# A change to a kernel

A Trainium2 kernel in raw Bass. Each change is traced through the code before it is run; then its result is given, and at the end why.

## The inputs

From the reference program:

~~~python
D_MODEL = 2048
BATCH = 1
SEQ = 256
DEPTH = 1
CHUNK = 64
N_META = 16
Q_BLOCK = 128
N_BRANCH = 2
BRANCH_WIDTH = D_MODEL // 2
HD_A = 128
H_A = BRANCH_WIDTH // HD_A
KV_A = H_A // 2
ROT_A = HD_A // 4
H_IDX = D_MODEL // 128
D_IDX = 64
ROT_IDX = D_IDX // 4
TOPK_MAX = 256
DK_B = 128
H_B = BRANCH_WIDTH // DK_B
DV_B = BRANCH_WIDTH // H_B
ROPE_THETA = 500000.0
EPS = 1e-6
SPLIT_SIZES = (H_A * HD_A, KV_A * HD_A, KV_A * HD_A, BRANCH_WIDTH,
               H_IDX * D_IDX, D_IDX, H_IDX,
               H_B * DK_B, H_B * DK_B, H_B * DV_B, BRANCH_WIDTH,
               N_BRANCH * D_MODEL)
N_IN = sum(SPLIT_SIZES)
GRID_W = 64
CTX_LEN = 256
D_MIX = D_MODEL
HEAD_DIM = 128
NA_WIDTH = D_MIX // 2
NA_HEADS = NA_WIDTH // HEAD_DIM
NA_KH = 8
NA_KW = 16
FN_WIDTH = D_MIX // 4
FN_GROUPS = 4
FN_GROUP_DIM = FN_WIDTH // FN_GROUPS
HY_WIDTH = D_MIX - NA_WIDTH - FN_WIDTH
HY_ORDER = 2
HY_BANDS = 16
HY_EMB = 1 + 2 * HY_BANDS
HY_FILTER_HIDDEN = 64
HY_FAST_DECAY = 0.3
def setup_inputs(seed=0):
    out = dict(first_inputs(seed))
    for name, value in second_inputs(seed + 1).items():
        if name != "x":
            out[name + "_2"] = value
    return out
def setup_inputs(seed=0):
    import zlib
    import numpy as np
    out = dict(_drawn_inputs(seed))
    spreads = {}
    factors = {'hgrn_lb_logits': 8.0,
     'norm_g': 4.465,
     'q_norm_g': 8.0,
     'k_norm_g': 8.0,
     'idx_k_norm_g': 8.0,
     'hgrn_out_norm_g': 21.387,
     'norm1_g_2': 39.354,
     'norm2_g_2': 38.294,
     'na_rpb_2': 200.0,
     'hy_conv_b_2': 200.0,
     'hy_b1_2': 8.0,
     'hy_b2_2': 8.0,
     'hy_freq_2': 8.0,
     'hy_bias_2': 37.088,
     'mix_norm_g_2': 200.0,
     'ffn_conv_b_2': 54.655,
     'final_norm_g_2': 20.584}
    for name, (base, spread) in spreads.items():
        noise = np.random.default_rng([zlib.crc32(name.encode()), seed]).standard_normal(out[name].shape)
        drawn = base * np.exp(spread * noise) if base else spread * noise
        out[name] = jnp.asarray(drawn.astype(out[name].dtype))
    for name, factor in factors.items():
        out[name] = (out[name] * factor).astype(out[name].dtype)
    return out
~~~

## The kernel

This version passes the check below. Parts that the changes do not touch are left out, as marked.

~~~python
import concourse.bass as bass
from concourse import mybir
from contextlib import ExitStack
import numpy as np
D = 2048
KT = D // 128
SEQ = 256
META = 16
T = META + SEQ
TOPK = 64
EPS = 1e-6
NEG = -1e30
# ... lines 13 to 16 left out
RING = 4
MEM = 544
# ... lines 19 to 22 left out
V_QN, V_KN, V_ON, V_LB, V_FCB, V_FCW2 = 240, 241, 242, 243, 259, 303
V_FCW0, V_FCW1, V_IK, V_END = 347, 391, 435, 436
PHASES = [("FB", "Tall", 4), ("QB", "Tx", 4), ("IB", "Tall", 4), ("QI", "Tx", 4), ("K", "K", 1), ("KA", "Tall", 2),
          ("QA", "Tx", 4), ("VA", "Tall", 2), ("ZB", "Tx", 4), ("ZA", "Tx", 4), ("GA", "Tx", 8), ("GB", "Tx", 8),
          ("E", "BR", 8), ("F", "T", 8),
          ("G", "T", 4), ("H", "N2", 4), ("IH", "T", 6), ("IF", "T", 2), ("J", "N2", 4), ("IQ", "T", 8),
          ("OA", "T8", 8), ("OB", "T8", 8),
          ("L", "T", 44), ("M0", "DN", 11), ("M1", "DN", 11)]
U0, NU, UNITS, C0, CHUNK = {}, {}, [], [], []
for _n, _k, _c in PHASES:
    U0[_n] = len(UNITS)
    NU[_n] = _c
    for _i in range(_c):
        C0.append(len(CHUNK))
        CHUNK += [(len(UNITS), _q) for _q in range(2 if _k == "T8" else 4)]
        UNITS.append((_n, _k, _i))
# ... lines 39 to 44 stand in the diff
ADA_PE, ADA_AT, ADA_SLOT, ADA_HALF, ADA_SUM = 32, {}, {}, {}, {}
def ada_tile_at(u, off, sum_at=None):
    n = len(ADA_SLOT)
    pair = CHUNK[C0[u]:C0[u + 1]][-1][1] == 1
    ADA_AT[u + pair, 0 if pair else 1] = n
    ADA_SLOT[n] = C0[u] + off
    if n >= ADA_PE:
        ADA_HALF[C0[u] + off] = n, 0
        ADA_HALF[C0[u] + off + 1] = n, 1
        ADA_SUM[n] = (sum_at, sum_at + 1024) if isinstance(sum_at, int) else sum_at
for _u in range(1, 33):
    ada_tile_at(_u, -1)
for _n in ("GB", "E"):
    for _u in (0, 1, 2, 4, 5, 6):
        ada_tile_at(U0[_n] + _u, -2, 2048)
for _u in range(0, 8, 2):
    ada_tile_at(U0["F"] + _u, -2, 20480)
for _u in range(8):
    ada_tile_at(U0["G"] + _u, -2, 24320)
for _u in range(1, 8):
    ada_tile_at(U0["IH"] + _u, -2, 10240)
ada_tile_at(U0["J"], -2, 4096)
for _u in (2, 3):
    ada_tile_at(U0["J"] + _u, -2, 6144)
for _u in (1, 2, 3):
    ada_tile_at(U0["IQ"] + _u, -2, 8192)
for _u in (4, 5, 6, 7):
    ada_tile_at(U0["IQ"] + _u, -2, (21504, 20480))
for _u in range(0, 14, 2):
    ada_tile_at(U0["OA"] + _u, -2, (21504, 20480))
for _u in range(1, 32, 2):
    ada_tile_at(U0["L"] + _u, -2, 22528)
# ... lines 77 to 85 left out
for _u, (_n, _k, _i) in enumerate(UNITS):
    for _h in range((C0[_u + 1] - C0[_u]) // 2):
# ... lines 88 to 90 left out
        if (_u, _h) in ADA_AT:
            ENTRY["ada", ADA_AT[_u, _h]] = len(RELEASE)
            _n = ADA_AT[_u, _h]
# ... lines 94 to 98 left out
PL_AT, _k = {}, 0
# ... lines 100 to 118 left out
def evacuated(u, p):
    return (u - p) // 2 + 1 if u >= p else 0
def program(nc, A, out):
# ... lines 122 to 126 left out
    with ctx:
        top = [MEM]
        def at(name, shape, offset, dt=F32):
            return nc.alloc_sbuf_tensor_at(name, shape, dt, offset=4 * offset)
        def sb(name, shape, dt=F32):
            t = at(name, shape, top[0], dt)
            top[0] += -(-int(np.prod(shape[1:])) // 8) * 8
            return t
        sems = {}
        def S(name):
            if name not in sems:
                sems[name] = ctx.enter_context(nc.semaphore(name))
            return sems[name]
# ... lines 140 to 157 stand in the diff
        mean1 = sb("mean1", [128, 128])
        cols = sb("cols", [128, V_END])
        ptmp = sb("ptmp", [128, 2, T])
        stat = sb("stat", [128, 64])
        small = sb("small", [128, 128])
        modL = sb("modL", [128, 96])
        modC = sb("modC", [128, 32])
        gains = sb("gains", [128, 48])
        cst = sb("cst", [128, 16, 32])
        ones32 = sb("ones32", [128, 32])
        ps = [ctx.enter_context(nc.psum_tensor(f"ps{i}", [128, 512], F32)) for i in range(8)]
        def R(a, *shape):
            n = int(np.prod(shape))
            v = arena[:, a:a + n]
            return v.rearrange("p (a b) -> p a b", a=shape[0]) if len(shape) == 2 else v
        def RA(a, *shape):
            return R(21300 + a, *shape)
        def rx(v, n):
            return v.rearrange("p (a b) -> p a b", a=n)
# ... lines 177 to 179 left out
        q_b, z_b = R(0, 2048), R(0, 2048)
# ... lines 181 to 185 left out
        gates = R(4096, 2, 4096)
# ... lines 187 to 189 left out
        q_i, o_a = R(18576, 2048), R(18576, 2048)
        v_b = R(20624, 3, 1024)
        z_a = R(20624, 2048)
# ... lines 193 to 210 left out
        L, P, PT = R(13920, 2, T), R(14464, 4, T), R(15552, 2, 384)
        sqq = [R(15104, 512), R(15616, 512), R(27824, 512), R(14592, 512)]
        rq, rqs = small[:, 108:124], small[:, 72:88]
        x1T = R(0, KT, 256)
# ... lines 215 to 221 left out
        kcT = R(12288, 8 * 256)
# ... lines 223 to 233 left out
        fT, y2f = R(20480, 1024), R(20480, 2, 512)
# ... lines 235 to 243 left out
        qkT = R(4096, 16 * 256)
# ... lines 245 to 247 left out
        Uraw = R(25856, 48, 64)
        flip, kcol = R(28928, 128), R(29056, 64)
        scr_n = R(4096, 1024)
# ... lines 251 to 257 stand in the diff
        w_br = A["w_branch"].rearrange("l b (kt p) n -> p (l b kt) n", p=128)
        w_o = A["w_out"].rearrange("l (kt p) n -> p (l kt) n", p=128)
        w_ada = A["ada_w_2"].rearrange("l (kt p) n -> p (l kt) n", p=128)
# ... lines 261 to 264 left out
        def chunk_of(c):
            u, q = CHUNK[c]
            w = 576 if UNITS[u][1] == "K" else CW
            e = ENTRY["w", u, q // 2]
            return u, q, w, e, raw[e % RING][:, w * (q % 2):w * (q % 2) + w]
        def slots(first, last=None):
            last = last or first
            return range(START[first], C0[U0[last] + NU[last]])
        def wait_evacs(eng, u):
            for p in range(2):
                eng.wait_ge(S(f"gemm_free{p}"), evacuated(u, p))
# ... lines 276 to 291 left out
        def _(sp):
            sp.dma_start(cols[:, :], A["vecT"]).then_inc(S("vec_in"), 16)
# ... lines 294 to 301 left out
            def load(src, u, c, k0=0):
                for h in range((C0[u + 1] - C0[u]) // 2):
                    e = ENTRY["w", u, h]
                    slot_free(e)
                    dst = rx(raw[e % RING][:, :], 8)
                    if e == 0:
                        for k in (0, 4):
                            sp.dma_start(dst[:, k:k + 4, :], src[:, k:k + 4, c:c + UC]).then_inc(S("loaded0" if k else "first_in"), 16)
                            load_x(3 if k else 2)
                    else:
                        sp.dma_start(dst, src[:, k0 + 8 * h:k0 + 8 * h + 8, c:c + UC]).then_inc(S(f"loaded{e % RING}"), 16)
# ... lines 313 to 371 left out
            for i in range(4):
                load(w_in2, U0["G"] + i, 1024 + UC * i)
                if i == 1:
                    sp.wait_ge(S("pl_lo"), 32)
                    sp.wait_ge(S("ada_sum"), 1)
                    for dst, src in ((w3[0:64, :], A["hy_w3_2"].rearrange("a k n -> (a k) n")), (kF, A["k_F"]), (kG, A["k_G"]),
                                     (win, A["k_win"]), (bias_row[0:1, :], A["hy_bias_2"].rearrange("a b n -> a (b n)"))):
                        sp.dma_start(dst, src).then_inc(S("fil_in"), 16)
# ... lines 380 to 407 left out
            for i in range(44):
                load(w_up, U0["L"] + i, FF * (i % 2) + UC * (i // 2))
                if i == 4:
                    sp.wait_ge(S("mm"), START["L"])
# ... lines 412 to 424 left out
        def _(pool):
# ... lines 426 to 433 left out
        def _(act):
# ... lines 435 to 439 left out
            def chain(ins):
                n_chain[0] += 1
                ins.then_inc(S("act_chain"), 1)
                act.wait_ge(S("act_chain"), n_chain[0])
            def hi(c):
# ... lines 445 to 451 left out
                nc.scalar.activation(whi[c % 4][:, 0:w], src, ACT.Copy).then_inc(S("split_hi"), 1)
            def down_hi(u):
                i = u - U0["M0"]
                if i < 11:
                    wait_evacs(act, U0["L"] + min(4 * i + 3, 43))
                if i >= 2:
                    act.wait_ge(S("mm"), C0[u - 1])
                k = 4 * (u % 2)
                nc.scalar.activation(dhi[:, k:k + 4, :], rx(actT[:, 1024 * (i % 11):1024 * (i % 11) + 1024], 4), ACT.Copy)\
                    .then_inc(S("dn_hi"), 1)
# ... lines 462 to 471 stand in the diff
                for t in range(2):
                    c = nc.scalar.activation(dst[:, t, UC * i:UC * i + UC], ps[2 * p + t][:, 0:UC], ACT.Copy)
                c.then_inc(S(f"gemm_free{p}"), 1)
            def evacuate(u):
                name, _, i = UNITS[u]
                p = u % 2
                if name == "QB":
                    if i == 0:
                        act.wait_ge(S("pl_lo"), 16)
                    ev_T(u, q_b[:, 512 * i:512 * i + 512], 256)
                elif name in ("IB", "VA"):
                    k = 2 * i + (8 if name == "VA" else 0)
                    act.wait_ge(S("mm"), C0[u + 1])
# ... lines 485 to 490 left out
                    c.then_inc(S(f"gemm_free{p}"), 1)
                elif name == "QI":
                    ev_T(u, q_i[:, 512 * i:512 * i + 512], 256)
                elif name == "K":
                    act.wait_ge(S("mm"), C0[u + 1])
                    nc.scalar.activation(kiT[:, :], ps[2 * p][:, 0:T], ACT.Copy)
                    nc.scalar.activation(wiT[0:16, :], ps[2 * p + 1][0:16, 0:256], ACT.Copy).then_inc(S(f"gemm_free{p}"), 1)
                elif name == "KA":
                    ev_T(u, k_a[:, 2 * T * i:2 * T * i + 2 * T], T)
                elif name == "QA":
                    act.wait_ge(S("mm"), C0[u + 1])
# ... lines 502 to 505 left out
                    for h in range(2):
                        nc.scalar.activation(sqq[i][:, 256 * h:256 * h + 256], ps[2 * p + h][:, 0:256], ACT.Square).then_inc(S("x_sq"), 1)
                        c = nc.scalar.activation(q_a[:, 512 * i + 256 * h:512 * i + 256 * h + 256], ps[2 * p + h][:, 0:256], ACT.Copy,
                                                 scale=cols[:, V_QN:V_QN + 1])
                    c.then_inc(S(f"gemm_free{p}"), 1)
# ... lines 511 to 531 left out
                elif name == "IH":
                    if i >= 2:
                        act.wait_ge(S("hy_tp"), 2 * i - 2)
                    act.wait_ge(S("mm"), C0[u + 1])
                    for h in range(2):
                        j = 2 * i + h
                        nc.scalar.activation(cv[:, j % 4, :], ps[2 * p + h][:, 0:256], ACT.Identity,
                                             scale=cols[:, V_HCW + 12 + j:V_HCW + 13 + j], bias=cols[:, V_HCB + j:V_HCB + j + 1])\
                            .then_inc(S("cv_mid"), 1)
                elif name == "IF":
                    if i == 0:
                        act.wait_ge(S("fil"), 4)
                    ev_T(u, fT[:, 512 * i:512 * i + 512], 256)
                elif name == "IQ":
                    if i == 0:
                        act.wait_ge(S("ys"), 4)
                    if i == 1:
# ... lines 549 to 570 stand in the diff
                dst, k = (v_b, n) if n < 8 else (v_a, n - 8)
                act.wait_ge(S("vt_tp"), n + 1)
                nc.scalar.activation(dst[0:META, 0, 128 * k:128 * k + 128], ps[6][0:META, 0:128], ACT.Copy)
                nc.scalar.activation(dst[:, 1:3, 128 * k:128 * k + 128], rx(ps[6][:, 128:384], 2), ACT.Copy).then_inc(S("vt_tok"), 1)
            def slot(c):
                u, q = CHUNK[c]
                name, _, i = UNITS[u]
                if q == 0 and u + 1 < len(UNITS) and UNITS[u + 1][1] == "DN":
                    down_hi(u + 1)
# ... lines 580 to 589 stand in the diff
                        act.wait_ge(S("ada_mm"), CLOSE[k][1] + 1)
                    else:
                        act.wait_ge(S("ada_sum"), k - 1)
                    act.wait_ge(S("ada_tp"), k)
                    nc.scalar.activation(ada_rows[k], ps[7][:, :], ACT.Copy).then_inc(S("ada_copied"), 1)
            def silu(z):
                nc.scalar.activation(z, z, ACT.Silu).then_inc(S("z_silu"), 1)
            def recurrence(s):
# ... lines 598 to 600 left out
                if s == S_SIG:
                    wait_evacs(act, U0["FB"] + 3)
# ... lines 603 to 607 left out
                if s == S_QB:
                    wait_evacs(act, U0["QB"] + 3)
                    nc.scalar.activation(q_b, q_b, ACT.Silu).then_inc(S("hg_q"), 1)
# ... lines 611 to 617 left out
                if s == S_KD + 1:
                    act.wait_ge(S("kd_diff"), 1)
                    nc.scalar.activation(KD, KD, ACT.Exp, scale=-1.0).then_inc(S("kd_exp"), 1)
                h = s - S_KDT
                if 0 <= h < 8:
# ... lines 623 to 626 left out
                    nc.scalar.activation(KDT[:, h % 2, 128:256], ps[4 + h % 2][:, 128:256], ACT.Copy).then_inc(S("kd_t"), 1)
# ... lines 628 to 633 left out
                if 0 <= g < 4:
                    act.wait_ge(S("hg_mean"), g + 1)
                    nc.scalar.activation(ort[:, 512 * g:512 * g + 512], ps[6][:, :], ACT.Sqrt, bias=epsc).then_inc(S("hg_root"), 1)
# ... lines 637 to 641 left out
            def attention(s):
# ... lines 643 to 647 left out
                if 0 <= c < NNORM and not odd:
# ... lines 649 to 652 left out
                    nc.scalar.activation(rt[:, c % 2, 0:w], ps[4][:, 0:w], ACT.Sqrt, bias=epsc).then_inc(S("nk_root"), 1)
# ... lines 654 to 672 left out
                if 0 <= b < 16:
# ... lines 674 to 677 left out
                    nc.scalar.activation(PT[:, b % 2, 128:384], ps[6][:, 128:384], ACT.Copy).then_inc(S("at_pt"), 1)
                if s == S_Y:
                    wait_evacs(act, U0["ZB"] + 3)
                    silu(z_b)
                if s == S_Y + 1:
                    wait_evacs(act, U0["ZA"] + 3)
                    silu(z_a)
                q = s - S_Y - 2
                if 0 <= q < 4:
# ... lines 687 to 690 left out
                    nc.scalar.activation(y_hi[:, k:k + 4, :], rx(y, 4), ACT.Copy).then_inc(S("y_hi_set"), 1)
            def raw_planes(g):
                act.wait_ge(S(f"x_in{g}"), 16)
                for kt in range(4 * g, 4 * g + 4):
                    nc.scalar.activation(r_hi[:, kt, :], xT[:, kt, :], ACT.Copy, scale=cols[:, V_NG + kt:V_NG + kt + 1]).then_inc(S("raw_hi"), 1)
# ... lines 696 to 713 left out
            for i in range(2):
                nc.scalar.activation(cst[:, :, i], cols[:, V_C + 16 * i:V_C + 16 * i + 16], ACT.Silu).then_inc(S("cst_set"), 1)
            for c in slots("FB", "GB"):
                slot(c)
                u, q = CHUNK[c]
                if c == 3:
                    act.wait_ge(S("x_mean"), 1)
                    nc.scalar.activation(root0, ps[4][:, 0:T], ACT.Sqrt, scale=128.0 / D, bias=epsc).then_inc(S("x_root"), 1)
                for kt in PL_AT.get(c - 1, []):
                    act.wait_ge(S("pl_tmp"), kt + 1)
                    nc.scalar.activation(phi[:, kt, :], xT[:, kt, :], ACT.Copy).then_inc(S("pl_hi"), 1)
                if (u, q) in TURN_AT:
                    tokens_of(TURN_AT[u, q])
                if c == S_QN + 1:
                    act.wait_ge(S("x_mean"), 2)
                    nc.scalar.activation(rq, ps[6][:, 0:16], ACT.Sqrt, bias=epsc).then_inc(S("x_root"), 1)
                if u == U0["K"] + 1 and q == 0:
                    act.wait_ge(S("wi_tp"), 1)
# ... lines 732 to 738 stand in the diff
                    if g == 0:
                        act.wait_ge(S("x_in0"), 32)
                    if g >= 2:
                        act.wait_ge(S("sq_add"), g - 1)
                    nc.scalar.activation(rx(sq_c[:, min(g, 1), :], 4), ctxT[:, 4 * g:4 * g + 4, :], ACT.Square).then_inc(S("x_sq"), 1)
                if s == S_CQ + 8:
                    act.wait_ge(S("x_mean"), 3)
                    nc.scalar.activation(rootc, ps[4][:, 0:256], ACT.Sqrt, scale=128.0 / D, bias=epsc).then_inc(S("x_root"), 1)
                kt = s - S_CX
                if 0 <= kt < 16:
# ... lines 749 to 751 left out
                    nc.scalar.activation(c_hi[:, kt, :], ctxT[:, kt, :], ACT.Identity, bias=modC[:, kt:kt + 1]).then_inc(S("pl_hi"), 1)
            def squares(s, k, first, sqx, total):
                u, q = CHUNK[s]
                i = u - U0[first] - 1
                if q == 0 and 0 <= i < 8:
                    act.wait_ge(S(f"gemm_free{(u - 1) % 2}"), evacuated(u - 1, (u - 1) % 2))
# ... lines 758 to 760 left out
            def root(k, dst):
                act.wait_ge(S("res_mean"), k + 1)
                nc.scalar.activation(dst, ps[6][:, 0:256], ACT.Sqrt, scale=128.0 / D, bias=epsc).then_inc(S("res_root"), 1)
            def stream_hi(k, kt, shift):
                act.wait_ge(S("res_tmp"), 16 * k + kt + 1)
                nc.scalar.activation(phi[:, kt, 0:256], ptmp[:, kt % 2, 0:256], ACT.Identity, bias=shift).then_inc(S("res_hi"), 1)
            def filters(s):
                for i, (src, dst) in enumerate(((hid0, hid0), (hid, hid))):
                    if s == S_SIN + 2 + 4 * i:
                        act.wait_ge(S("sin_arg"), i + 1)
                        nc.scalar.activation(dst[0:64, :], src[0:64, :], ACT.Sin).then_inc(S("sin"), 1)
                for o in range(2):
                    m = s - S_FIL - 9 * o - 4
                    if 0 <= m < 4:
                        n = 4 * o + m
                        act.wait_ge(S("ks_m"), n + 1)
                        nc.scalar.activation(Ksp[o][:, m, :], ps[4 + m % 2][:, :], ACT.Copy).then_inc(S("ksp"), 1)
                    if m == 4:
                        act.wait_ge(S("ks_mm"), o + 1)
                        act.wait_ge(S("ksp"), 4 * o + 4)
                        nc.scalar.activation(Ksp[o][0:1, 2, :], ps[4][0:1, :], ACT.Copy).then_inc(S("nyq"), 1)
            def tokens_of_hyena(n):
# ... lines 783 to 785 left out
                nc.scalar.activation(u_tok[:, :, 128 * n:128 * n + 128], rx(ps[6][:, 0:256], 2), ACT.Copy).then_inc(S("hy_tok"), 1)
            def row_norm(i, src, n, scr):
# ... lines 788 to 790 left out
                nc.scalar.activation(stat[:, 20 + k:21 + k], stat[:, k:k + 1], ACT.Sqrt, scale=1.0 / n, bias=epsc).then_inc(S("row_root"), 1)
            def mixes(s):
# ... lines 793 to 806 left out
                if 0 <= t < 2:
                    act.wait_ge(S("fl_mm"), t + 1)
                    nc.scalar.activation(y2f[:, t, :], ps[6 + t][:, :], ACT.Copy).then_inc(S("fl_out"), 1)
# ... lines 810 to 817 left out
            def pair_hi(g, kt, dst, bank):
# ... lines 819 to 823 left out
                for j in range(2):
                    nc.scalar.activation(ptmp2[:, 256 * j:256 * j + 256], ps[bank][:, 256 * j:256 * j + 256], ACT.Copy,
                                         scale=cols[:, V_MIX + kt + j:V_MIX + kt + j + 1]).then_inc(S("mix_tmp"), 1)
                act.wait_ge(S("mix_tmp"), 2 * g + 2)
                nc.scalar.activation(dst, rx(ptmp2, 2), ACT.Copy).then_inc(S("mix_hi"), 1)
            def neighbourhood(s):
# ... lines 830 to 838 left out
                if b is not None:
# ... lines 840 to 844 left out
                    nc.scalar.activation(PT2[:, b % 2, :], ps[6][:, :], ACT.Copy).then_inc(S("at_pt"), 1)
# ... lines 846 to 850 left out
                    row_norm(4 + t, y2a[:, t, :], 1024, scr_n)
            for c in slots("E", "OB"):
                slot(c)
# ... lines 854 to 859 stand in the diff
                    act.wait_ge(S("merged"), i)
                    nc.scalar.activation(phi[:, 2 * i - 2:2 * i, 0:256], rx(gates[:, 0, 512 * i - 512:512 * i], 2), ACT.Copy)\
                        .then_inc(S("y_hi_set"), 1)
                context(c)
                squares(c, 0, "F", sqx_f, sum_f)
                if c == START["G"] + 3:
                    root(0, root1)
                if 0 <= c - S_X1 - 1 < 16:
                    kt = c - S_X1 - 1
                    stream_hi(0, kt, modL[:, kt:kt + 1])
# ... lines 870 to 879 left out
            for c in slots("L", "M1"):
                slot(c)
                kt = c - START["L"] - 8
                if 0 <= kt < 16:
                    act.wait_ge(S("x2_tp"), kt + 1)
                    nc.scalar.activation(x2[:, :, 128 * kt:128 * kt + 128], rx(ps[4 + kt % 2][:, 0:256], 2), ACT.Copy).then_inc(S("x2_set"), 1)
# ... lines 886 to 890 left out
            for t in range(2):
# ... lines 892 to 894 left out
                nc.scalar.activation(stat[:, 35 + t:36 + t], stat[:, 15 + t:16 + t], ACT.Sqrt, scale=1.0 / D, bias=epsc).then_inc(S("rms_last"), 1)
        @block.vector
        def _(dve):
# ... lines 898 to 902 left out
            def chain(ins):
                n_chain[0] += 1
                ins.then_inc(S("dve_chain"), 1)
                dve.wait_ge(S("dve_chain"), n_chain[0])
# ... lines 907 to 909 left out
            def lo(c):
# ... lines 911 to 924 left out
            def first_planes(s):
                for kt in PL_AT.get(s - 2, []):
                    dve.wait_ge(S("pl_hi"), kt + 1)
                    v.tensor_tensor(plo[:, kt, :], xT[:, kt, :], phi[:, kt, :].bitcast(F32), ALU.subtract).then_inc(S("pl_lo"), 1)
# ... lines 929 to 932 left out
            def forget(u, i):
# ... lines 934 to 937 left out
                dve.wait_ge(S("mm"), C0[u + 1])
                for h in range(2):
                    m = v.tensor_tensor(f_flat[:, T * (2 * i + h):T * (2 * i + h) + T], ps[2 * p + h][:, 0:T], inv0, ALU.mult)
                m.then_inc(S(f"gemm_free{p}"), 1)
            def ada_half(c):
                if c not in ADA_HALF:
                    return
                n, half = ADA_HALF[c]
# ... lines 946 to 952 left out
                elif n == CLOSE[3][0]:
                    dve.wait_ge(S("mm"), START["F"])
# ... lines 955 to 965 left out
                else:
                    dve.wait_ge(S("ada_acc"), ada_done(n) - 3 + half)
                    t = v.scalar_tensor_tensor(total, x, by, R(ADA_SUM[n - 1][half], 1024), ALU.mult, ALU.add)
                t.then_inc(S("ada_acc"), 1)
            def modulation(k):
# ... lines 971 to 980 left out
                if sec == SC1:
                    v.scalar_tensor_tensor(gains[:, 0:16], modL[:, 16:32], 1.0, cols[:, V_N1:V_N1 + 16], ALU.add, ALU.mult).then_inc(S("gains_set"), 1)
                    v.scalar_tensor_tensor(gains[:, 16:32], modC[:, 16:32], 1.0, cols[:, V_N1:V_N1 + 16], ALU.add, ALU.mult).then_inc(S("gains_set"), 1)
                if sec == SC2:
                    v.scalar_tensor_tensor(gains[:, 32:48], modL[:, 64:80], 1.0, cols[:, V_N2:V_N2 + 16], ALU.add, ALU.mult).then_inc(S("gains_set"), 1)
            def merge(u, i):
                p = u % 2
                dve.wait_ge(S("mm"), C0[u + 1])
                dve.wait_ge(S("g_sig"), i + 1)
                for h in range(2):
                    ga = gates[:, 0, 256 * (2 * i + h):256 * (2 * i + h) + 256]
                    gb = gates[:, 1, 256 * (2 * i + h):256 * (2 * i + h) + 256]
                    v.tensor_tensor(ga, ga, ps[2 * p + h][:, 0:256], ALU.mult)
                    m = v.tensor_tensor(gb, gb, ps[2 * p + h][:, 256:512], ALU.mult)
                m.then_inc(S(f"gemm_free{p}"), 1)
                dve.wait_ge(S(f"gemm_free{p}"), evacuated(u, p))
                v.tensor_tensor(gates[:, 0, 512 * i:512 * i + 512], gates[:, 0, 512 * i:512 * i + 512],
                                gates[:, 1, 512 * i:512 * i + 512], ALU.add).then_inc(S("merged"), 1)
            def resid(u, i):
                p = u % 2
# ... lines 1001 to 1017 stand in the diff
                for h in range(2):
                    j = 2 * i + h
                    dve.wait_ge(S("cv_mid"), j + 1)
                    v.scalar_tensor_tensor(cv[:, j % 4, 1:256], ps[2 * p + h][:, 0:255], cols[:, V_HCW + j:V_HCW + j + 1],
                                           cv[:, j % 4, 1:256], ALU.mult, ALU.add).then_inc(S("cv_left"), 1)
                for h in range(2):
                    j = 2 * i + h
                    dve.wait_ge(S("cv_left"), j + 1)
                    v.scalar_tensor_tensor(cv[:, j % 4, 0:255], ps[2 * p + h][:, 1:256], cols[:, V_HCW + 24 + j:V_HCW + 25 + j],
# ... lines 1027 to 1051 stand in the diff
                if q == 0 and u + 1 < len(UNITS) and UNITS[u + 1][1] == "DN":
                    down_lo(u + 1)
                if c + 4 < CHUNKS:
                    lo(c + 4)
                if c + 1 == C0[u + 1]:
                    if name == "FB":
                        forget(u, i)
                    elif name == "E":
                        merge(u, i)
                    elif name == "F":
                        resid(u, i)
                    elif name in ("OA", "OB"):
# ... lines 1064 to 1071 stand in the diff
            l0, l1 = cols[:, V_LB:V_LB + 8], cols[:, V_LB + 8:V_LB + 16]
            def halves(t, m):
                return t.rearrange("p (n two m) -> p n two m", two=2, m=m)
# ... lines 1075 to 1102 left out
            def recurrence(s):
# ... lines 1104 to 1155 left out
                if s == S_KD + 3:
                    dve.wait_ge(S("b_exp"), 1)
                    v.tensor_tensor(Qt, q_b, dist, ALU.mult).then_inc(S("q_in"), 1)
# ... lines 1159 to 1171 left out
            scale = 128 ** -0.5
            def attention(s):
# ... lines 1174 to 1176 left out
                if 0 <= c < NNORM and not odd:
                    chunk, w, sh, _, gain, _ = rope_of(c)
# ... lines 1179 to 1343 left out
            def spectrum(o, m):
                K = Ksp[o]
# ... lines 1346 to 1427 left out
            for c in slots("E", "OB"):
                slot(c)
                i = CHUNK[c][0] - U0["E"]
                if 1 <= i <= 8 and CHUNK[c][1] == 1:
                    dve.wait_ge(S("y_hi_set"), 4 + i)
                    v.tensor_tensor(plo[:, 2 * i - 2:2 * i, 0:256], rx(gates[:, 0, 512 * i - 512:512 * i], 2),
                                    phi[:, 2 * i - 2:2 * i, 0:256].bitcast(F32), ALU.subtract).then_inc(S("y_lo_set"), 1)
# ... lines 1435 to 1488 left out
                dve.wait_ge(S("rms_last"), t + 1)
                chain(v.reciprocal(stat[:, 55 + t:56 + t], stat[:, 35 + t:36 + t]))
                v.scalar_tensor_tensor(x2[:, t, :], x2[:, t, :], stat[:, 55 + t:56 + t], fgb, ALU.mult, ALU.mult).then_inc(S("final"), 1)
# ... lines 1492 to 1497 stand in the diff
                p = u % 2
                pe.wait_ge(S("split_lo"), c + 1)
                if kind == "DN":
# ... lines 1501 to 1503 left out
                elif q == 0 and u >= 2:
                    pe.wait_ge(S(f"gemm_free{p}"), (u - p) // 2)
                wh, wl = whi[c % 4], wlo[c % 4]
                xh, xl = {"E": (y_hi, y_lo), "G": (c_hi, c_lo), "H": (c_hi, c_lo)}.get(name, (phi, plo))
                if name == "FB":
# ... lines 1509 to 1511 left out
                if kind in ("Tall", "Tx", "T", "T8", "K", "BR"):
                    cc = {"Tall": slice(0, T), "Tx": slice(META, T), "K": slice(0, T)}.get(kind, slice(0, 256))
                    n = 144 if kind == "K" else UC
                    for h in range(2):
                        m = 16 if kind == "K" and h == 1 else 128
                        if kind == "K" and h == 1:
                            cc = slice(META, T)
                        w = cc.stop - cc.start
                        b = 256 * (q // 2) if kind == "BR" else 0
                        o = ps[2 * p + h][0:m, b:b + w]
                        for k4 in range(4):
                            kt = 4 * q + k4
                            k = slice(n * k4 + 128 * h, n * k4 + 128 * h + m)
                            if u == 0 and h == 0:
                                pe.wait_ge(S("raw_lo"), kt + 1)
                            st, en = kt == 0, c + 1 == C0[u + 1] and k4 == 3
# ... lines 1528 to 1536 stand in the diff
                        for nb in range(2):
                            o = ps[(4 if name == "M0" else 0) + 2 * t + nb][:, :]
                            k = slice(512 * nb, 512 * nb + 512)
                            xk = dhi[:, kd, 128 * t:128 * t + 128]
                            yk = dlo[:, kd, 128 * t:128 * t + 128]
                            st, en = i == 0 and q == 0, i == 10 and q == 3
                            mm(o, xk, wh[:, k], start=st, stop=False)
                            mm(o, yk, wh[:, k], start=False, stop=False)
                            l = mm(o, xk, wl[:, k], start=False, stop=en)
# ... lines 1546 to 1591 left out
            def to_tokens(n):
                u = (U0["IB"] if n < 8 else U0["VA"] - 4) + n // 2
                pe.wait_ge(S(f"gemm_free{u % 2}"), evacuated(u, u % 2))
# ... lines 1595 to 1653 left out
            def attention(s):
                c, odd = (s - S_NK) // 2, (s - S_NK) % 2
                if 1 <= c <= 13 and not odd:
                    chunk, w, _, _, _, pm = rope_of(c - 1)
# ... lines 1658 to 1891 left out
            for c in slots("E", "OB"):
                u, q = CHUNK[c]
                name, _, i = UNITS[u]
# ... lines 1895 to 1940 left out
def constants():
    f = np.float32
    K = {"k_id": np.eye(128, dtype=f)}
# ... lines 1944 to 1981 left out
    F = np.concatenate([c, s], 1)
    K["k_F"] = np.ascontiguousarray(F.reshape(2, 128, 512).transpose(1, 0, 2)).astype(f)
    G = 2 * F.T / 512
# ... lines 1985 to 1992 left out
    L = 256
# ... lines 1994 to 2045 left out
~~~

## The check

Each version is built for the chip and then run in the instruction-level simulator with its race detector on. The run must end, and the outputs must be finite and agree with the reference within bounds. A version can fail by a data race, a semaphore race, a deadlock, NaN or inf, wrong values, a read of memory that it has not written, or a refusal by the build. The simulator fills memory that was never written with NaN and refuses most reads of bytes that still belong to an earlier tile.

## Change 1, to the kernel above

~~~diff
--- before.py
+++ after.py
@@ -39,6 +39,11 @@
 CHUNKS = len(CHUNK)
 C0.append(CHUNKS)
 START = {_n: C0[U0[_n]] for _n in U0}
+PAIRED = ("QB", "QI", "ZB", "ZA", "GA", "GB", "F", "G", "IF", "IQ", "OA", "OB", "L")
+LOW_OUT = {}
+for _u, (_n, _k, _i) in enumerate(UNITS):
+    if _n in PAIRED and _n not in ("F", "OA", "OB"):
+        LOW_OUT[_u] = len(LOW_OUT) + 1
 FF = 5632
 SECTIONS = 6
 SH1, SC1, G1, SH2, SC2, G2 = range(SECTIONS)
@@ -140,18 +145,19 @@
         raw = [sb(f"raw{i}", [128, RW]) for i in range(RING)]
         whi = [sb(f"whi{i}", [128, CW], F32R) for i in range(4)]
         wlo = [sb(f"wlo{i}", [128, CW], F32R) for i in range(4)]
-        phi = sb("phi", [128, KT, T], F32R)
-        plo = sb("plo", [128, KT, T], F32R)
+        planes = sb("planes", [128, 2, KT, T], F32R)
+        phi, plo = planes[:, 0], planes[:, 1]
         base = top[0]
         arena = sb("arena", [128, 29496])
         r_hi = at("r_hi", [128, KT, T], base + 18576, F32R)
         r_lo = at("r_lo", [128, KT, T], base + 22928, F32R)
         y_hi = at("y_hi", [128, KT, 256], base + 12288, F32R)
         y_lo = at("y_lo", [128, KT, 256], base + 23696, F32R)
-        c_hi = at("c_hi", [128, KT, 256], base + 4096, F32R)
-        c_lo = at("c_lo", [128, KT, 256], base + 8192, F32R)
-        o_hi = at("o_hi", [128, 8, 256], base + 25856, F32R)
-        o_lo = [at("o_lo0", [128, 4, 256], base + 27904, F32R), at("o_lo1", [128, 4, 256], base + 17408, F32R)]
+        c_planes = at("c_planes", [128, 2, KT, 256], base + 4096, F32R)
+        c_hi, c_lo = c_planes[:, 0], c_planes[:, 1]
+        o_planes = at("o_planes", [128, 12, 256], base + 25856, F32R)
+        o_hi = o_planes[:, 0:8, :]
+        o_lo = [o_planes[:, 8:12, :], at("o_lo1", [128, 4, 256], base + 17408, F32R)]
         dhi = at("dhi", [128, 8, 256], base + 24576, F32R)
         dlo = at("dlo", [128, 8, 256], base + 26624, F32R)
         ident = sb("ident", [128, 128])
@@ -251,7 +257,7 @@
         x2 = R(16384, 2, D)
         g2b, fgb = R(20480, D), R(22528, D)
         actT = R(4096, 44 * 256)
-        cgt = R(15360, 2, 256)
+        cgt, gsum = R(15360, 2, 256), R(15872, 2, 256)
         t_out, scr_x = R(0, 512), R(1024, 1024)
         ada_rows = [ada_row] * 3 + [R(28296, 512)] * 2 + [R(28672, 512)]
         w_in = A["w_in"].rearrange("l (kt p) n -> p (l kt) n", p=128)
@@ -462,10 +468,11 @@
             epsc = small[:, 0:1]
             def ev_T(u, dst, n):
                 p = u % 2
+                pair = UNITS[u][0] in PAIRED
                 act.wait_ge(S("mm"), C0[u + 1])
                 for h in range(2):
-                    c = nc.scalar.activation(dst[:, n * h:n * h + n], ps[2 * p + h][:, 0:n], ACT.Copy)
-                c.then_inc(S(f"gemm_free{p}"), 1)
+                    c = nc.scalar.activation(dst[:, n * h:n * h + n], ps[2 * p + h][:, 256 * pair:256 * pair + n], ACT.Copy)
+                c.then_inc(S("low_out" if pair else f"gemm_free{p}"), 1)
             def ev_N(u, dst, i):
                 p = u % 2
                 act.wait_ge(S("mm"), C0[u + 1])
@@ -549,22 +556,27 @@
                         act.wait_ge(S("ada_acc"), ada_done(HOP_IQ))
                     k = 2048 * (i % 2) + 512 * (i // 2)
                     ev_T(u, qkT[:, k:k + 512], 256)
+                elif name == "L":
+                    if i % 2:
+                        ev_T(u, actT[:, 256 * (i - 1):256 * (i - 1) + 512], 256)
+                    else:
+                        ev_T(u, gsum[:, :, :].rearrange("p a b -> p (a b)"), 256)
                 elif name == "J":
                     if i == 0:
                         act.wait_ge(S("ada_acc"), ada_done(HOP_J))
                     ev_N(u, v2, i)
-            def glu_mid(u):
-                p = u % 2
+            def glu(c):
+                u, q = CHUNK[c]
                 i = u - U0["L"]
-                if i % 2 == 0:
-                    act.wait_ge(S("mm"), C0[u + 1])
+                if UNITS[u][0] != "L" or i % 2 == 0:
+                    return
+                if q == 1:
+                    wait_evacs(act, u - 1)
                     for h in range(2):
-                        if u - 1 >= U0["L"]:
-                            act.wait_ge(S(f"gemm_free{1 - p}"), evacuated(u - 1, 1 - p))
-                        nc.scalar.activation(cgt[:, h, :], ps[2 * p + h][:, 0:256], ACT.Identity,
-                                             scale=cols[:, V_FCW1 + i + h:V_FCW1 + i + h + 1],
-                                             bias=cols[:, V_FCB + i + h:V_FCB + i + h + 1]).then_inc(S("cv_mid"), 1)
-                else:
+                        nc.scalar.activation(cgt[:, h, :], gsum[:, h, :], ACT.Identity,
+                                             scale=cols[:, V_FCW1 + i - 1 + h:V_FCW1 + i + h],
+                                             bias=cols[:, V_FCB + i - 1 + h:V_FCB + i + h]).then_inc(S("cv_mid"), 1)
+                if q == 3:
                     act.wait_ge(S("cv_all"), 12 + i + 1)
                     nc.scalar.activation(cgt[:, :, :], cgt[:, :, :], ACT.Gelu_apprx_tanh).then_inc(S("gelu"), 1)
             def tokens_of(n):
@@ -580,10 +592,8 @@
                 if c + 4 < CHUNKS:
                     hi(c + 4)
                 if c + 1 == C0[u + 1]:
-                    if name == "L":
-                        glu_mid(u)
-                    else:
-                        evacuate(u)
+                    evacuate(u)
+                glu(c)
                 if c in CLOSE_AT:
                     k = CLOSE_AT[c]
                     if k < 2:
@@ -732,7 +742,6 @@
                     nc.scalar.activation(wi[:, :, :], rx(ps[6][:, 0:32], 2), ACT.Copy, scale=16 ** -0.5 * 64 ** -0.5).then_inc(S("wi_set"), 1)
                 recurrence(c)
                 attention(c)
-            wait_evacs(act, U0["GB"] + 7)
             def context(s):
                 g = s - S_CQ
                 if 0 <= g < 4:
@@ -854,6 +863,8 @@
                 u, q = CHUNK[c]
                 i = u - U0["E"]
                 if i < 8 and q == 1:
+                    if i == 0:
+                        wait_evacs(act, U0["GB"] + 7)
                     g = gates[:, :, 512 * i:512 * i + 512]
                     nc.scalar.activation(g, g, ACT.Sigmoid).then_inc(S("g_sig"), 1)
                 if 1 <= i <= 8 and q == 0:
@@ -1001,17 +1012,59 @@
                 dve.wait_ge(S("mm"), C0[u + 1])
                 if i % 4 == 0:
                     dve.wait_ge(S("xt_in"), 16 + 4 * i)
-                for h in range(2):
-                    c = x1T[:, 2 * i + h, :]
-                    m = v.tensor_tensor(c, c, ps[2 * p + h][:, 0:256], ALU.add)
+                for half in range(2):
+                    for h in range(2):
+                        c = x1T[:, 2 * i + h, :]
+                        m = v.tensor_tensor(c, c, ps[2 * p + h][:, 256 * half:256 * half + 256], ALU.add)
+                    if half == 0:
+                        chain(m)
                 m.then_inc(S(f"gemm_free{p}"), 1)
             def resid2(u, i):
                 p = u % 2
                 dve.wait_ge(S("mm"), C0[u + 1])
+                for half in range(2):
+                    for h in range(2):
+                        kt = 2 * i + h
+                        c = x1T[:, kt, :]
+                        m = v.scalar_tensor_tensor(c, ps[2 * p + h][:, 256 * half:256 * half + 256],
+                                                   modL[:, 16 * G1 + kt:16 * G1 + kt + 1], c, ALU.mult, ALU.add)
+                    if half == 0:
+                        chain(m)
+                m.then_inc(S(f"gemm_free{p}"), 1)
+            def add_high(u):
+                name, _, i = UNITS[u]
+                p = u % 2
+                w = 512 * i
+                if name == "QB":
+                    dst = q_b[:, w:w + 512]
+                elif name == "QI":
+                    dst = q_i[:, w:w + 512]
+                elif name == "ZB":
+                    dst = z_b[:, w:w + 512]
+                elif name == "ZA":
+                    dst = z_a[:, w:w + 512]
+                elif name == "GA":
+                    dst = gates[:, 0, w:w + 512]
+                elif name == "GB":
+                    dst = gates[:, 1, w:w + 512]
+                elif name == "G":
+                    dst = kcT[:, w:w + 512]
+                elif name == "IF":
+                    dst = fT[:, w:w + 512]
+                elif name == "IQ":
+                    k = 2048 * (i % 2) + 512 * (i // 2)
+                    dst = qkT[:, k:k + 512]
+                elif i % 2:
+                    dst = actT[:, 256 * (i - 1):256 * (i - 1) + 512]
+                else:
+                    dst = gsum[:, :, :].rearrange("p a b -> p (a b)")
+                dve.wait_ge(S("low_out"), LOW_OUT[u])
                 for h in range(2):
-                    kt = 2 * i + h
-                    c = x1T[:, kt, :]
-                    m = v.scalar_tensor_tensor(c, ps[2 * p + h][:, 0:256], modL[:, 16 * G1 + kt:16 * G1 + kt + 1], c, ALU.mult, ALU.add)
+                    m = v.tensor_tensor(dst[:, 256 * h:256 * h + 256], dst[:, 256 * h:256 * h + 256], ps[2 * p + h][:, 0:256], ALU.add)
+                if name == "L" and i % 2:
+                    chain(m)
+                    dve.wait_ge(S("gelu"), i // 2 + 1)
+                    m = v.tensor_tensor(dst, dst, cgt[:, :, :].rearrange("p a b -> p (a b)"), ALU.mult)
                 m.then_inc(S(f"gemm_free{p}"), 1)
             def convolve(u, i):
                 p = u % 2
@@ -1027,25 +1080,18 @@
                                            cv[:, j % 4, 0:255], ALU.mult, ALU.add).then_inc(S("cv_all"), 1)
                 dve.wait_ge(S("cv_all"), 2 * i + 2)
                 dve.sem_inc(S(f"gemm_free{p}"), 1)
-            def glu(u, i):
-                p = u % 2
-                if i % 2 == 0:
+            def glu(c):
+                u, q = CHUNK[c]
+                i = u - U0["L"]
+                if UNITS[u][0] == "L" and i % 2 == 1 and q == 2:
                     for h in range(2):
-                        dve.wait_ge(S("cv_mid"), 12 + i + (h + 1))
-                        v.scalar_tensor_tensor(cgt[:, h, 1:256], ps[2 * p + h][:, 0:255], cols[:, V_FCW0 + i + h:V_FCW0 + i + h + 1],
+                        dve.wait_ge(S("cv_mid"), 12 + i - 1 + (h + 1))
+                        v.scalar_tensor_tensor(cgt[:, h, 1:256], gsum[:, h, 0:255], cols[:, V_FCW0 + i - 1 + h:V_FCW0 + i + h],
                                                cgt[:, h, 1:256], ALU.mult, ALU.add).then_inc(S("cv_left"), 1)
                     for h in range(2):
-                        dve.wait_ge(S("cv_left"), 12 + i + (h + 1))
-                        v.scalar_tensor_tensor(cgt[:, h, 0:255], ps[2 * p + h][:, 1:256], cols[:, V_FCW2 + i + h:V_FCW2 + i + h + 1],
+                        dve.wait_ge(S("cv_left"), 12 + i - 1 + (h + 1))
+                        v.scalar_tensor_tensor(cgt[:, h, 0:255], gsum[:, h, 1:256], cols[:, V_FCW2 + i - 1 + h:V_FCW2 + i + h],
                                                cgt[:, h, 0:255], ALU.mult, ALU.add).then_inc(S("cv_all"), 1)
-                    dve.wait_ge(S("cv_all"), 12 + i + 2)
-                    dve.sem_inc(S(f"gemm_free{p}"), 1)
-                else:
-                    dve.wait_ge(S("gelu"), i // 2 + 1)
-                    dve.wait_ge(S("mm"), C0[u + 1])
-                    for h in range(2):
-                        m = v.tensor_tensor(actT[:, 256 * (i - 1) + 256 * h:256 * (i - 1) + 256 * h + 256], cgt[:, h, :], ps[2 * p + h][:, 0:256], ALU.mult)
-                    m.then_inc(S(f"gemm_free{p}"), 1)
             def slot(c):
                 u, q = CHUNK[c]
                 name, _, i = UNITS[u]
@@ -1064,8 +1110,9 @@
                         resid2(u, i)
                     elif name == "IH":
                         convolve(u, i)
-                    elif name == "L":
-                        glu(u, i)
+                if q == 0 and u - 1 in LOW_OUT:
+                    add_high(u - 1)
+                glu(c)
                 k = CLOSE_AT.get(c - 2)
                 if k is not None and CLOSE[k][2] != G2:
                     modulation(k)
@@ -1492,6 +1539,10 @@
         @block.tensor
         def _(pe):
             mm = nc.tensor.matmul
+            def both(name, kt, cc):
+                if name == "OA":
+                    return o_planes[:, kt:kt + 9:8, :]
+                return (c_planes if name == "G" else planes)[:, :, kt, cc]
             def chunk(c):
                 u, q = CHUNK[c]
                 name, kind, i = UNITS[u]
@@ -1528,9 +1579,18 @@
                             if kind == "BR":
                                 st, en = kt % 8 == 0, kt % 8 == 7
                             xk, yk = xh[:, k4 if name == "OA" else kt, cc], xl[:, k4 if name == "OA" else kt, cc]
-                            mm(o, wh[:, k], xk, start=st, stop=False)
-                            mm(o, wh[:, k], yk, start=False, stop=False)
-                            l = mm(o, wl[:, k], xk, start=False, stop=en)
+                            if name in PAIRED and not (name == "OA" and q == 1):
+                                pair = rx(ps[2 * p + h][:, :], 2)
+                                if not en:
+                                    mm(pair, wh[:, k], both(name, kt, cc), start=st, stop=False)
+                                    l = mm(o, wl[:, k], xk, start=False, stop=False)
+                                else:
+                                    mm(o, wl[:, k], xk, start=False, stop=False)
+                                    l = mm(pair, wh[:, k], both(name, kt, cc), start=False, stop=True)
+                            else:
+                                mm(o, wh[:, k], xk, start=st, stop=False)
+                                mm(o, wh[:, k], yk, start=False, stop=False)
+                                l = mm(o, wl[:, k], xk, start=False, stop=en)
                 elif kind == "DN":
                     kd = 4 * p + q
                     for t in range(2):
~~~

### Trace

1. Hunks in order.
- Tables: `PAIRED` and `LOW_OUT`, a 1-based count of paired units without F, OA, OB.
- Allocations: `phi`/`plo` become views of `planes`, `c_hi`/`c_lo` of `c_planes`, `o_hi`/`o_lo[0]` of `o_planes`.
- `gsum` is added at arena 15872.
- `ev_T` reads columns 256:512 for paired units and increments `low_out`, not `gemm_free`.
- ACT gets an L branch in `evacuate`; `glu_mid` becomes `glu(c)`.
- `wait_evacs(act, U0["GB"] + 7)` moves into E0, q 1.
- DVE: `resid` and `resid2` add two halves; `add_high` is new; `glu` is rewritten; `slot` calls them.
- PE: `both`, and one wide matmul over hi and lo planes into 512 columns of `ps[2p+h]`.

2. Do the merged buffers keep their bytes? `planes` holds 2*16*272 = 8704 words, the former sum, so `base` stays. `c_planes` runs 4096 to 12288, with `c_lo` at 8192 as before. `o_planes` starts at 25856; block 8 is 25856+2048 = 27904, the old `o_lo0`, and it ends at 28928, where `flip` begins. Writers use the same bytes through `phi`, `plo`, `o_hi` and `o_lo`. Closed.

3. Is the wide matmul legal? `planes[:, :, kt, cc]` is [128, 2, 256] with steps 4352 and 1. `Tx` gives `slice(META, T)`, width 256; T and T8 give 0:256. The output `rx(ps[...], 2)` is [128, 2, 256], 512 fp32, exactly one bank, as the Trainium skill's PSUM page allows. The kernel already streams 512 columns of F32R in M0. For OA, `kt:kt+9:8` at kt 0 gives blocks 0 and 8; at kt 3 it gives 3 and 11, the last block of 12. Partitions come from dim 0. Closed.

4. Does accumulation stay right? For kt 0 the pair carries `start=st` and clears the bank, writing both halves: low = wh*xh, high = wh*xl. Then `mm(o, wl, xk)` adds to the low half, whose bits are set. A middle kt accumulates both. At `en` the narrow product goes first and the pair last. Low + high is the former three-term sum. Closed.

5. What happens in OA q 1? It is excluded because `o_lo[1]` sits at 17408, outside `o_planes`. It adds all three products to the low half with `start=False`, as st is only at kt 0. The high half keeps the q 0 lo products. It never gets `stop=True`. The Trainium skill's PSUM page says `last_mm` has no observable effect, so the data is right; whether the simulator objects is not shown. `resid2` adds both halves, giving the full sum. The lines choosing xh and xl for OA are left out; the k4 index fits a slice per q.

6. Is `resid` safe in place? Half 0 writes x1T for h 0 and h 1, then `chain(m)` waits for the second completion on a FIFO engine. Only then does half 1 read them. `gemm_free` rides on the last read of the banks. `resid2` has the same shape, and gain times (low + high) distributes. Closed.

7. Is the handoff ACT to DVE ordered? ACT waits `mm >= C0[u+1]`, copies columns 256:512 for h 0 and 1, and increments `low_out`. DVE waits `LOW_OUT[u]`, then adds columns 0:256 of the same banks. First: QB0 is 1; QB3 is 4; QI0 is 5, with IB between unpaired. ACT evacuates in unit order, so the value N means exactly unit N. The two engines never read a bank at once. The visible callers fit; those of ZB, ZA, GA, GB and G are left out. Each tensor_tensor has one PSUM input. Closed for the printed parts.

8. Does `gemm_free` still count one per unit? Paired units in `LOW_OUT` get it from `add_high(u - 1)` at q 0 of u. PE waits for `(u - p) // 2` at q 0 of a unit two later, so increments of one parity stay ordered across ACT and DVE. L43's comes at M0 q 0, in the L to M1 loop. Closed.

9. Can the later evacuation deadlock? DVE at slot C0[u] runs `lo(c + 4)` before `add_high(u-1)`. It needs `hi(c+4)`, from the ACT slot with the same c. ACT may therefore not wait for unit u-1 before its slot C0[u]. The old GB7 wait stood before ACT slot START["E"] and would have closed such a cycle. It now sits at E0 q 1, after ACT has issued hi(START["E"] + 4); DVE can reach `add_high(GB7)`. It precedes the first Sigmoid on gates. That one closes.

10. Other waits on paired units include `wait_evacs(act, U0["QB"] + 3)` at S_QB, ZB+3 at S_Y, ZA+3 at S_Y+1. Were S_QB equal to START["IB"]-1, step 9's cycle would close; at START["IB"] or later it does not, since `slot(c)` precedes `recurrence(c)`. The constants are left out, as are the PE waits on IF and IQ. This remains a risk, not a finding.

11. L, first pair. At the end of L0 ACT puts the high half in `gsum`; at L1 q 0 DVE adds low and frees. At L1 q 1 ACT does `wait_evacs(act, u - 1)` and writes `cgt`, cv_mid 13 and 14. At L1 q 2 DVE waits 12+1-1+1 = 13 and 14, then cv_left 13 and 14, and raises cv_all to 14. At L1 q 3 ACT evacuates L1 into actT[0:512], waits `cv_all` 12+1+1 = 14, and increments gelu to 1. At L2 q 0 DVE adds, chains, waits gelu 1, multiplies by cgt, frees. IH supplied 12 of each count, so this agrees.

12. Reuse in L. ACT overwrites `gsum` at the end of L2, after its cv_all wait at L1 q 3 covered DVE's reads. `cgt` is rewritten at L3 q 1 after waiting both parities through L2, covering the multiply of L1. Last pair, i = 43: columns V_FCW1+42 and +43, dst 256*42 to 11264, the end of `actT`; cv_all 56 equals 12+44; gelu 22. Closed.

13. Does anything hold 15872 to 16384 in L? `actT` ends at 15360, `cgt` at 15872, `x2` starts at 16384. `PT` and `sqq[1]` overlap but belong to the first loop. Some arena names are left out; no printed one conflicts.

14. Down projection: `down_hi` for i = 0, at L43 q 0, waits for L3; i = 10, at M0 unit 9, waits for L43, freed at M0 q 0. Both come after the multiply. M1's banks 0 to 3 follow that transitively. Closed.

15. Weighing. No printed line yields a failure. The largest open risks are the hidden slot constants of step 10 (deadlock) and hidden readers that relied on ACT order. The riskiest new access is DVE's low-half add beside ACT's high-half copy, closed by `dve.wait_ge(S("low_out"), LOW_OUT[u])`. The moved GB7 wait removes the one cycle that can be seen. A pass is expected.

Verdict before the run: it passes the check (chance of passing: 71 in 100).

### Result

The version passed the check. It also gave the right result on a Trainium2 chip.

## Why change 1 passed

A near version read memory that it had not written, or went out of bounds:

~~~text
RuntimeError: Attempt to read data for sbuf tensor region_75 (id: 32) accessed memory that's potentially conflicting with
  - phi_61 (line 135, 
~~~

From that version to this one:

~~~diff
--- before.py
+++ after.py
@@ -146,6 +146,6 @@
         whi = [sb(f"whi{i}", [128, CW], F32R) for i in range(4)]
         wlo = [sb(f"wlo{i}", [128, CW], F32R) for i in range(4)]
-        phi = sb("phi", [128, KT, T], F32R)
-        plo = sb("plo", [128, KT, T], F32R)
+        planes = sb("planes", [128, 2, KT, T], F32R)
+        phi, plo = planes[:, 0], planes[:, 1]
         base = top[0]
         arena = sb("arena", [128, 29496])
@@ -154,11 +154,11 @@
         y_hi = at("y_hi", [128, KT, 256], base + 12288, F32R)
         y_lo = at("y_lo", [128, KT, 256], base + 23696, F32R)
-        c_hi = at("c_hi", [128, KT, 256], base + 4096, F32R)
-        c_lo = at("c_lo", [128, KT, 256], base + 8192, F32R)
-        o_hi = at("o_hi", [128, 8, 256], base + 25856, F32R)
-        o_lo = [at("o_lo0", [128, 4, 256], base + 27904, F32R), at("o_lo1", [128, 4, 256], base + 17408, F32R)]
+        c_planes = at("c_planes", [128, 2, KT, 256], base + 4096, F32R)
+        c_hi, c_lo = c_planes[:, 0], c_planes[:, 1]
+        o_planes = at("o_planes", [128, 12, 256], base + 25856, F32R)
+        o_hi = o_planes[:, 0:8, :]
+        o_lo = [o_planes[:, 8:12, :], at("o_lo1", [128, 4, 256], base + 17408, F32R)]
         dhi = at("dhi", [128, 8, 256], base + 24576, F32R)
         dlo = at("dlo", [128, 8, 256], base + 26624, F32R)
-        region = at("region", [128, base + 29496 - MEM], MEM, F32R)
         ident = sb("ident", [128, 128])
         mean1 = sb("mean1", [128, 128])
@@ -743,5 +743,4 @@
                 recurrence(c)
                 attention(c)
-            wait_evacs(act, U0["GB"] + 7)
             def context(s):
                 g = s - S_CQ
@@ -865,4 +864,6 @@
                 i = u - U0["E"]
                 if i < 8 and q == 1:
+                    if i == 0:
+                        wait_evacs(act, U0["GB"] + 7)
                     g = gates[:, :, 512 * i:512 * i + 512]
                     nc.scalar.activation(g, g, ACT.Sigmoid).then_inc(S("g_sig"), 1)
@@ -1539,13 +1540,8 @@
         def _(pe):
             mm = nc.tensor.matmul
-            PHI = base - 2 * KT * T
-            PLANES = {"FB": (base + 18576, base + 22928, T), "E": (base + 12288, base + 23696, 256), "G": (base + 4096, base + 8192, 256)}
-            PLANES["H"] = PLANES["G"]
-            def both(name, kt, first, w):
-                hi, lo, n = PLANES.get(name, (PHI, PHI + KT * T, T))
-                a, b = hi + n * kt + first, lo + n * kt + first
+            def both(name, kt, cc):
                 if name == "OA":
-                    a, b = base + 25856 + 256 * kt, (base + 27904 if kt < 4 else base + 17408) + 256 * (kt % 4)
-                return bass.AP(region, a - MEM, [[region.shape[1], 128], [b - a, 2], [1, w]])
+                    return o_planes[:, kt:kt + 9:8, :]
+                return (c_planes if name == "G" else planes)[:, :, kt, cc]
             def chunk(c):
                 u, q = CHUNK[c]
@@ -1584,12 +1580,12 @@
                                 st, en = kt % 8 == 0, kt % 8 == 7
                             xk, yk = xh[:, k4 if name == "OA" else kt, cc], xl[:, k4 if name == "OA" else kt, cc]
-                            if name in PAIRED:
+                            if name in PAIRED and not (name == "OA" and q == 1):
                                 pair = rx(ps[2 * p + h][:, :], 2)
                                 if not en:
-                                    mm(pair, wh[:, k], both(name, kt, cc.start, w), start=st, stop=False)
+                                    mm(pair, wh[:, k], both(name, kt, cc), start=st, stop=False)
                                     l = mm(o, wl[:, k], xk, start=False, stop=False)
                                 else:
                                     mm(o, wl[:, k], xk, start=False, stop=False)
-                                    l = mm(pair, wh[:, k], both(name, kt, cc.start, w), start=False, stop=True)
+                                    l = mm(pair, wh[:, k], both(name, kt, cc), start=False, stop=True)
                             else:
                                 mm(o, wh[:, k], xk, start=st, stop=False)
~~~

The likeliest break was the new wide matmul operand, which must read a hi plane and a lo plane in one access pattern. Both planes must be written under the tensor that is read. Here `phi, plo = planes[:, 0], planes[:, 1]` makes the writers' names views of `planes`, and `c_planes` and `o_planes` do the same for G and OA. The reader `both` indexes those same tensors. In OA, `o_lo1` is a separate allocation at 17408, so `not (name == "OA" and q == 1)` keeps the three narrow products there.

The near version read through `region`, a separate allocation over the same bytes, while `phi` stayed its own allocation. The message names both: a read of `region_75` conflicts with `phi_61`. The deciding rule comes from the message and the check's statement: most reads of bytes still held by another tensor are refused, even at the right address. That near fault is likely the checker's only, since the addresses computed were the same.

The near version also kept `wait_evacs(act, U0["GB"] + 7)` ahead of the E loop. By the code, DVE frees GB7 only at START["E"], after `lo(c + 4)`, which likely needs ACT's `hi(c + 4)` of that slot. No run shows that cycle (not run); the wait now sits at E0, q 1, after that `hi`.

The trace in hindsight. The forecast was right. Step 2 decided it, though only partly: it checked that the writers use the same bytes through views, but not that reader and writer must share one allocation, which the near run shows is the rule. Step 15 accordingly ranked DVE's low-half add as the riskiest access. Step 13 is incomplete: `y_hi`, 12288 to 16384, also covers `gsum`; it is E's operand, before L. Steps 5, 7, 10 and 13 rested partly on left-out lines. The pass settles in the simulator the hidden slot constants of step 10, the missing stop on OA's high half, the unseen `low_out` callers and the hidden arena names. The chip run gave the right result too. Step 9's cycle was reasoned correctly but is not shown by a run.

To carry over. When one operand is widened to span two buffers, check that the reader and every writer go through views of one allocation, not merely that the addresses agree, and exclude any part that lives in a separate allocation.
